# A change to a kernel

A Trainium2 kernel in raw Bass. Each change is traced through the code before it is run; then its result is given, and at the end why.

## The inputs

From the reference program:

~~~python
D_MODEL = 1024
BATCH = 1
SEQ = 256
DEPTH = 2
CHUNK = 64
N_A_LAYERS = DEPTH // 2
N_B_LAYERS = DEPTH - N_A_LAYERS
N_DENSE_LAYERS = (DEPTH + 1) // 2
N_MOE_LAYERS = DEPTH // 2
A_HEADS = 8
A_HEAD_DIM = D_MODEL // A_HEADS
A_WIDTH = A_HEADS * A_HEAD_DIM
A_CONV = 4
A_IN_COLS = 4 * A_WIDTH + 2 * A_HEADS
B_Q_HEADS = 16
B_KV_HEADS = 4
B_HEAD_DIM = 64
B_GROUP = B_Q_HEADS // B_KV_HEADS
WINDOW = 128
WINDOW_CHUNKS = WINDOW // CHUNK
BAND = (WINDOW_CHUNKS + 1) * CHUNK
REL_BUCKETS = 32
REL_MAX_DIST = 128
D_FF = 2816
N_EXPERTS = 8
TOP_K = 2
D_FF_EXPERT = 3584
MOE_BLOCK = 256
EPS = 1e-6
kernel_name = "hybrid_yoco_deltanet_swa_sink_moe"
_drawn_inputs = setup_inputs
def setup_inputs(seed: int = 0) -> dict:
    key = jax.random.key(seed)
    ks = iter(jax.random.split(key, 32))
    f32 = jnp.float32
    def nrm(shape, scale):
        return jax.random.normal(next(ks), shape, f32) * scale
    def gain(shape):
        return 1.0 + nrm(shape, 0.02)
    dt = jnp.exp(jax.random.uniform(next(ks), (N_A_LAYERS, A_HEADS), f32,
                                    math.log(1e-3), math.log(1e-1)))
    return {
        "x": nrm((BATCH, SEQ, D_MODEL), 1.0),
        "attn_norm_w": gain((DEPTH, D_MODEL)),
        "ffn_norm_w": gain((DEPTH, D_MODEL)),
        "a_w_in": nrm((N_A_LAYERS, D_MODEL, A_IN_COLS), D_MODEL ** -0.5),
        "a_conv_w": nrm((N_A_LAYERS, A_CONV, 3 * A_WIDTH), A_CONV ** -0.5),
        "a_a_log": jnp.log(jax.random.uniform(next(ks), (N_A_LAYERS, A_HEADS), f32, 1.0, 16.0)),
        "a_dt_bias": dt + jnp.log(-jnp.expm1(-dt)),
        "a_onorm_w": gain((N_A_LAYERS, A_HEAD_DIM)),
        "a_w_out": nrm((N_A_LAYERS, A_WIDTH, D_MODEL), A_WIDTH ** -0.5),
        "kv_norm_w": gain((D_MODEL,)),
        "w_kv": nrm((D_MODEL, 2 * B_KV_HEADS * B_HEAD_DIM), D_MODEL ** -0.5),
        "b_w_q": nrm((N_B_LAYERS, D_MODEL, B_Q_HEADS * B_HEAD_DIM), D_MODEL ** -0.5),
        "b_sinks": nrm((N_B_LAYERS, B_Q_HEADS), 0.5),
        "b_w_o": nrm((N_B_LAYERS, B_Q_HEADS * B_HEAD_DIM, D_MODEL), (B_Q_HEADS * B_HEAD_DIM) ** -0.5),
        "rel_bias": nrm((REL_BUCKETS, B_Q_HEADS), 0.5),
        "ffn_w_gate": nrm((N_DENSE_LAYERS, D_MODEL, D_FF), D_MODEL ** -0.5),
        "ffn_w_up": nrm((N_DENSE_LAYERS, D_MODEL, D_FF), D_MODEL ** -0.5),
        "ffn_w_down": nrm((N_DENSE_LAYERS, D_FF, D_MODEL), D_FF ** -0.5),
        "moe_router": nrm((N_MOE_LAYERS, D_MODEL, N_EXPERTS), D_MODEL ** -0.5),
        "moe_w_gate": nrm((N_MOE_LAYERS, N_EXPERTS, D_MODEL, D_FF_EXPERT), D_MODEL ** -0.5),
        "moe_w_up": nrm((N_MOE_LAYERS, N_EXPERTS, D_MODEL, D_FF_EXPERT), D_MODEL ** -0.5),
        "moe_w_down": nrm((N_MOE_LAYERS, N_EXPERTS, D_FF_EXPERT, D_MODEL), D_FF_EXPERT ** -0.5),
        "final_norm_w": gain((D_MODEL,)),
    }
def setup_inputs(seed=0):
    import zlib
    import numpy as np
    out = dict(_drawn_inputs(seed))
    spreads = {}
    factors = {'kv_norm_w': 4.477, 'b_sinks': 40.213, 'final_norm_w': 7.971}
    for name, (base, spread) in spreads.items():
        noise = np.random.default_rng([zlib.crc32(name.encode()), seed]).standard_normal(out[name].shape)
        drawn = base * np.exp(spread * noise) if base else spread * noise
        out[name] = __import__('jax').numpy.asarray(drawn.astype(out[name].dtype))
    for name, factor in factors.items():
        out[name] = (out[name] * factor).astype(out[name].dtype)
    return out
~~~

## The kernel

This version passes the check below. Parts that the changes do not touch are left out, as marked.

~~~python
import math
from contextlib import ExitStack
import numpy as np
import concourse.bass as bass
from concourse import mybir
F32 = mybir.dt.float32
F32R = mybir.dt.float32r
I32 = mybir.dt.int32
U32 = mybir.dt.uint32
ALU = mybir.AluOpType
ACT = mybir.ActivationFunctionType
AX = mybir.AxisListType
P = 128
T, D = 256, 1024
NT, KT = T // P, D // P
C = 64
NC = T // C
H, DH = 8, 128
NU = NT * H
CONV = 4
QH, KVH, HD = 16, 4, 64
PAIRS = QH // 2
BAND = 3 * C
BUCKETS, MAX_DIST = 32, 128
RELS = BAND + C - 1
FF, FS = 2816, 256
# ... lines 27 to 32 stand in the diff
EPS = 1e-6
LEVELS = 6
def bucket_table():
    rel = np.arange(RELS) - (2 * C + C - 1)
    nb = BUCKETS // 2
    exact = nb // 2
    dist = np.abs(rel)
# ... lines 40 to 44 left out
def constants():
# ... lines 46 to 60 left out
    add("later", same & (r[:, None] > r[None, :]))
# ... lines 62 to 79 left out
class Chain:
    def __init__(self, eng, sem):
        self.eng, self.sem, self.base, self.n = eng, sem, 0, 0
    def __call__(self, ins):
        self.n += 1
        ins.then_inc(self.sem, 1)
# ... lines 86 to 92 left out
def trunk(nc, ins, consts, cat, out):
    ctx = ExitStack()
    with ctx:
        def sb(name, shape, dt=F32):
            return ctx.enter_context(nc.sbuf_tensor(name, shape, dt))
        def sem(name):
            return ctx.enter_context(nc.semaphore(name))
        slot0 = -(-nc.sbuf_base // 64) * 64
        slot_space = sb("slot_space", [P, 3 * KT * 512 + 16])
        slot = [nc.alloc_sbuf_tensor_at(f"weights{k}", [P, KT * 512], F32, offset=slot0 + 4 * k * KT * 512)
# ... lines 103 to 106 left out
        xt = nc.alloc_sbuf_tensor_at("xt", [P, KT, T], F32, offset=xt0)
# ... lines 108 to 111 left out
        cst = sb("cst", [P, consts.shape[1]])
# ... lines 113 to 124 left out
        qhi = [rounded(f"qkv_hi{k}", 4096, ws0 + 4 * o_) for k, o_ in enumerate((11776, 16896))]
        qlo = [rounded(f"qkv_lo{k}", 4096, slot0 + 4 * k * KT * 512) for k in range(3)]
        x0h = rounded("qkv_x_hi", KT * T, ws0 + 4 * 24064)
        x0l = rounded("qkv_x_lo", KT * T, xn0)
# ... lines 129 to 134 left out
        bank = [ctx.enter_context(nc.psum_tensor(f"bank{k}", [P, 512], F32)) for k in range(8)]
        bias_rows = nc.dram_tensor("bias_rows", (QH, RELS + 1), F32, kind="Internal")
        def K(name):
            o, n = cat[name]
            return cst[:, o:o + n]
        def view(t, off, *dims):
            n = 1
            for d in dims:
                n *= d
            v = t[:, off:off + n]
            if len(dims) == 2:
                return v.rearrange("p (a b) -> p a b", b=dims[1])
            if len(dims) == 3:
                return v.rearrange("p (a b c) -> p a b c", b=dims[1], c=dims[2])
            return v
# ... lines 150 to 153 left out
        g8 = [view(s, 0, KT, 512) for s in slot]
        d4 = [view(s, 0, 4, D) for s in slot]
        kq = view(ws, 0, 2, H, T)
        vT = view(ws, 4096, H, T)
        conv = view(ws, 6144, 2, T)
        sq = view(ws, 6656, 2, H, T)
# ... lines 160 to 168 left out
        lgtri = view(ws, 20992, NU, C)
# ... lines 170 to 172 left out
        dec = view(ws, 23040, NU, C)
# ... lines 174 to 199 left out
        cw = view(sm, 24, CONV * 24)
# ... lines 201 to 241 left out
        half = view(sm, 694, 2)
# ... lines 243 to 247 left out
        loaded = [sem(f"loaded{k}") for k in range(3)]
        s_ss, s_rstd, s_xn, s_tp = sem("s_ss"), sem("s_rstd"), sem("s_xn"), sem("s_tp")
        s_xta, s_xtv = sem("s_xta"), sem("s_xtv")
        s_xth, s_xtl = sem("s_xth"), sem("s_xtl")
        q_hi, q_lo, q_lop, s_x0h, s_x0l = (sem(n) for n in ("q_hi", "q_lo", "q_lop", "s_x0h", "s_x0l"))
        s_h = sem("s_h")
# ... lines 254 to 260 stand in the diff
        s_gc, s_eg = sem("s_gc"), sem("s_eg")
        s_sq, s_sumsq, s_ssq, s_rkq = sem("s_sq"), sem("s_sumsq"), sem("s_ssq"), sem("s_rkq")
        s_brk, s_bme, s_egq, s_xg = sem("s_brk"), sem("s_bme"), sem("s_egq"), sem("s_xg")
        s_cwin, s_tlin, s_cst2, s_bexp = sem("s_cwin"), sem("s_tlin"), sem("s_cst2"), sem("s_bexp")
        s_lgtri, s_decmm, s_dec, s_bmm = sem("s_lgtri"), sem("s_decmm"), sem("s_dec"), sem("s_bmm")
        s_dbeta, s_gram, s_U = sem("s_dbeta"), sem("s_gram"), sem("s_U")
# ... lines 267 to 294 left out
        w_in, conv_w = ins["a_w_in"], ins["a_conv_w"]
        NATIVE = {0: 0, 2: 1, 3: 2, 4: 3}
        first_gate = view(slot[1], KT * FS, KT, FS)
        class Mlp:
            def __init__(self, g, u, t, d, act, hid, hT, hTl, first, cols):
                self.g, self.u, self.t, self.d, self.act, self.hid, self.hT, self.hTl = g, u, t, d, act, hid, hT, hTl
                self.first, self.cols = first, cols
# ... lines 302 to 306 left out
        def cols(w, c0, n):
            return w[:, c0:c0 + n].rearrange("(k p) n -> p k n", p=P)
        @block.sync
        def _(sp):
            sp.dma_start(h[:, :, :], ins["x"][0].rearrange("(t p) d -> p t d", p=P)).then_inc(s_x, 16)
            def load(k, dst, src, free=None, count=0):
                if free is not None:
                    sp.wait_ge(free, count)
# ... lines 315 to 321 stand in the diff
                    load(c % 3, g8[c % 3], cols(w, c0, 512), s_proj, 4 * (c - 3) + 4)
                else:
                    load(c % 3, g8[c % 3], cols(w, c0, 512), s_gate_mm, 2)
            wg, wu, wd = ins["ffn_w_gate"][0], ins["ffn_w_up"][0], ins["ffn_w_down"][0]
            gf = [view(s, 0, KT, FS) for s in slot]
            df = view(slot[2], 0, 2, D)
# ... lines 328 to 341 left out
            load(0, g8[0], cols(ins["w_kv"], 0, 512), w_lo[0], 2 * NF)
            load(1, g8[1], cols(ins["b_w_q"][0], 0, 512), w_lo[1], 2 * NF)
            load(2, g8[2], cols(ins["b_w_q"][0], 512, 512), w_lo[2], 2 * NF)
            mg, mu, md = ins["moe_w_gate"][0], ins["moe_w_up"][0], ins["moe_w_down"][0]
            sp.wait_ge(f_g, NF)
            sp.dma_start(view(first_chunk, 0, KT, ES), cols(mg[0], 0, ES)).then_inc(s_first, 16)
            load(0, g8[0], cols(ins["b_w_o"][0], 0, 512), s_vmm2, 1)
            load(1, g8[1], cols(ins["b_w_o"][0], 512, 512), s_qmm, 2)
            load(2, d4[2], md[0][0:ES, :].rearrange("(k p) n -> p k n", p=P), s_qmm, 4)
            load(0, g8[0], cols(mg[0], ES, ES), s_aw, 3)
            load(1, g8[1], cols(mu[0], 0, ES), s_aw, 4)
            load(1, g8[1], cols(mu[0], ES, ES), w_lo[1], 2 * NF + 2)
            sp.wait_ge(s_items, 1)
            n_more = sp.value_load(n_item[0:1, 0:1], min_val=E - 1, max_val=ITEMS - 1)
            def e_load(i, e, e1, last):
                def gu(k, w, x, f, s):
                    load(k, g8[k], w[bass.ds(x, 1), :, bass.ds(f * ES, ES)].rearrange("e (k p) n -> p (e k) n", p=P),
# ... lines 359 to 367 left out
                if not last:
# ... lines 369 to 371 left out
                if not last:
# ... lines 373 to 388 left out
        def _(pool):
            link = Chain(pool, pch)
            pool.dma_start(alog, ins["a_a_log"][0:1, :].to_broadcast([P, H])).then_inc(s_small, 16)
            pool.dma_start(dtb, ins["a_dt_bias"][0:1, :].to_broadcast([P, H])).then_inc(s_small, 16)
            pool.dma_start(onrow, ins["a_onorm_w"][0:1, :].to_broadcast([P, DH])).then_inc(s_small, 16)
            pool.dma_start(sinkrow, ins["b_sinks"][0:1, :].to_broadcast([P, QH])).then_inc(s_small, 16)
            pool.dma_start(relb[0:BUCKETS, :], ins["rel_bias"]).then_inc(s_relb, 16)
            def rstd(dst, src, n, sem_out, inv):
                link(pool.tensor_scalar(src, src, inv, EPS, ALU.mult, ALU.add))
                pool.tensor_tensor(dst, src, n, ALU.pow).then_inc(sem_out, 1)
            half2 = K("minus_half")
            def norm_rstd(k):
                for t in range(NT):
                    pool.wait_ge(s_ss, 2 * k + t + 1)
                    rstd(rs[:, k, t:t + 1], ss[:, k, t:t + 1], half2[:, 0:1], s_rstd, 1.0 / D)
            pool.wait_ge(s_const, 16)
# ... lines 405 to 411 stand in the diff
            pool.wait_ge(s_ssq, 2)
            pool.tensor_tensor(rkq.rearrange("p a b -> p (a b)"), ssq.rearrange("p a b -> p (a b)"), half2,
                               ALU.pow).then_inc(s_rkq, 1)
            pool.wait_ge(s_brk, 1)
            pool.tensor_tensor(dbeta, many(K("eye64"), NU), wide(brk, C), ALU.mult).then_inc(s_dbeta, 1)
            pool.wait_ge(s_rkq, 1)
            pool.tensor_tensor(drq, many(K("eye64"), NU), wide(rkq[:, 1, :], C), ALU.mult).then_inc(s_dbeta, 1)
            pool.dma_start(router[:, :, :], ins["moe_router"][0].rearrange("(k p) n -> p k n", p=P)).then_inc(s_router, 16)
# ... lines 420 to 439 left out
        def _(act):
            link = Chain(act, ach)
            names = [ins["attn_norm_w"][0:1, :], ins["ffn_norm_w"][0:1, :], None,
                     ins["attn_norm_w"][1:2, :], ins["ffn_norm_w"][1:2, :], None]
            names[2] = ins["kv_norm_w"].rearrange("(a n) -> a n", a=1)
            names[5] = ins["final_norm_w"].rearrange("(a n) -> a n", a=1)
            def row_load(k):
                if k >= 2:
                    act.wait_ge(s_xn, 2 * (k - 2) + 2)
                act.dma_start(rows[k % 2][:, :], names[k].to_broadcast([P, D])).then_inc(s_row[k % 2], 16)
            def squares(k, h_done=None, base=0, tiles=range(NT)):
                for t in tiles:
                    if h_done is not None:
                        act.wait_ge(h_done, base + 2 * t + 2)
                    act.activation(xt_junk, h[:, t, :], ACT.Square, accum_out=ss[:, k, t:t + 1]).then_inc(s_ss, 1)
                    if t == 0:
                        act.wait_ge(s_ss, 2 * k + 1)
            def turned(k, groups=range(4)):
                if k not in NATIVE:
                    for g in groups:
                        t, q = divmod(g, 2)
                        act.wait_ge(s_tp, 4 * k + g + 1)
                        act.activation(view(xth, 0, KT, T)[:, 4 * q:4 * q + 4, t * P:(t + 1) * P],
                                       bank[6 + q][:, :].rearrange("p (a b) -> p a b", b=P),
                                       ACT.Copy).then_inc(s_xth, 1)
                    return
                for g in (0, 2):
                    act.wait_ge(s_tp, 4 * k + g + 1)
                    act.activation(xt[:, 0:4, (g // 2) * P:(g // 2 + 1) * P],
                                   bank[6][:, :].rearrange("p (a b) -> p a b", b=P), ACT.Copy).then_inc(s_xta, 1)
            xt_junk = view(ws, 0, D)
            n0 = cat["minus_half"][0] + cat["minus_half"][1]
            act.dma_start(cst[:, 0:n0], consts[:, 0:n0]).then_inc(s_const, 16)
            row_load(0)
            act.dma_start(convrow[0:96, :], conv_w[0].rearrange("j (t c) -> (j t) c", c=P)).then_inc(s_cwin, 16)
# ... lines 475 to 503 stand in the diff
            act.wait_ge(s_small, 16 * 4)
            act.activation(alog, alog, ACT.Exp).then_inc(s_soft, 1)
# ... lines 506 to 527 stand in the diff
                               bank[[4, 6][n % 2]][:, :], ACT.Silu).then_inc(s_gate, 1)
            for lv in range(1, LEVELS):
                for g in range(2):
                    n = 2 * lv + g
                    act.wait_ge(s_X, n + 1)
                    act.activation(xs[:, g * 8:(g + 1) * 8, :], bank[g][:, :].rearrange("p (a b) -> p a b", b=C),
                                   ACT.Copy).then_inc(s_xs, 1)
            for g in range(2):
                act.wait_ge(s_wmm, g + 1)
                for par in range(2):
                    act.activation(wT[:, 8 * g:8 * g + 8, par, :], bank[2 + par][:, :].rearrange("p (a b) -> p a b", b=C),
                                   ACT.Copy).then_inc(s_w, 1)
            for n in range(NC):
                t, par = divmod(n, 2)
                r = slice(par * C, par * C + C)
# ... lines 543 to 547 left out
                for hh in range(H):
                    un = t * H + hh
                    a = act.activation(o2[r, hh, :], bank[2 + hh // 4][r, (hh % 4) * DH:(hh % 4 + 1) * DH],
                                       ACT.Copy, scale=egq[r, un:un + 1])
                a.then_inc(s_o1, 1)
            for g in range(4):
                act.wait_ge(s_otp, g + 1)
                act.activation(xt[:, 4 * (g % 2):4 * (g % 2) + 4, (g // 2) * P:(g // 2 + 1) * P],
                               bank[(5, 7, 0, 1)[g]][:, :].rearrange("p (a b) -> p a b", b=P),
                               ACT.Copy).then_inc(s_ot, 1)
            def w_round(m, k, s, freed=None, count=0):
                n = m.cols // 2
                seen = {0: PRE[0], 1: PRE[1], 2: PRE[2]}[k] if m is ffn else PRE_M[k]
                act.wait_ge(loaded[k], s * 16 + 16 * (seen + 1))
                if freed is not None:
                    act.wait_ge(freed, count)
                for j in range(2):
                    act.activation(whi[k][:, j * n:(j + 1) * n], slot[k][:, j * n:(j + 1) * n],
                                   ACT.Copy).then_inc(w_hi[k], 1)
            w_round(ffn, 1, 0)
            act.wait_ge(s_first_f, 16)
            for j in range(2):
                act.activation(view(whi[0], 1024 * j, 4, FS), first_gate[:, 4 * j:4 * j + 4, :],
                               ACT.Copy).then_inc(w_hi[0], 1)
# ... lines 572 to 576 left out
            def silu(m, s, first=False):
# ... lines 578 to 580 left out
                act.activation(act_h, bank[0][:, :], ACT.Silu).then_inc(m.act, 1)
            def hid_round(m, s):
                act.wait_ge(m.t, s + 1)
                act.activation(hTh[:, :], bank[2][:, :], ACT.Copy).then_inc(m.hT, 1)
# ... lines 585 to 607 left out
            act.activation(kN.rearrange("p a b -> p (a b)"), bank[0][:, :], ACT.Copy).then_inc(s_kT, 1)
# ... lines 609 to 620 left out
            for g in range(4):
                act.wait_ge(s_qmm, g + 1)
                act.activation(qT2[:, 2 * g:2 * g + 2, :], bank[3 + g % 2][:, :].rearrange("p (a b) -> p a b", b=T),
                               ACT.Copy, scale=HD ** -0.5).then_inc(s_qT, 1)
# ... lines 625 to 630 left out
            for n in range(NC):
                for g in range(PAIRS // 2):
# ... lines 633 to 638 left out
                    src = bank[6 + m % 2][:, :].rearrange("p (a b) -> p a b", b=P)
                    dst = pT[m % 2]
                    if nk == 1 or w == P:
                        act.activation(dst[0:w, 0:2 * nk, :], src[0:w, 0:2 * nk, :], ACT.Copy).then_inc(s_pTc, 2)
                    else:
                        act.activation(dst[:, 0:2, :], src[:, 0:2, :], ACT.Copy).then_inc(s_pTc, 1)
                        act.activation(dst[0:w, 2:4, :], src[0:w, 2:4, :], ACT.Copy).then_inc(s_pTc, 1)
            act.wait_ge(s_first, 16)
            for j in range(2):
                w_ = slice(2048 * j, 2048 * j + 2048)
                act.activation(whi[0][:, w_], first_chunk[:, w_], ACT.Copy).then_inc(w_hi[0], 1)
# ... lines 650 to 654 left out
            def gathered(n):
                for q in range(2):
                    act.wait_ge(m_gath, n * 2 + (q + 1))
                    act.activation(xeh[:, q * 512:(q + 1) * 512], bank[5 + q][:, :], ACT.Copy).then_inc(m_X, 1)
            def turned_back(i):
                act.wait_ge(m_Pt, i + 1)
                act.activation(PT, bank[7][:, 0:T], ACT.Copy).then_inc(m_PT, 1)
            def out_half(i):
                act.wait_ge(m_d, i * NE + NE)
                act.activation(ye[:, 0:512], bank[3][:, :], ACT.Copy).then_inc(m_y, 1)
            def e_pass(i, last):
# ... lines 666 to 670 left out
                rounds(moe, s0 + (NE - 1), extra=None if last else lambda: gathered(i + 1), more=not last, down=not last)
                if not last:
# ... lines 673 to 689 left out
        def _(dve):
# ... lines 691 to 700 left out
            def turned(k):
                for g in (1, 3):
                    dve.wait_ge(s_tp, 4 * k + g + 1)
                    dve.tensor_copy(xt[:, 4:8, (g // 2) * P:(g // 2 + 1) * P],
                                    bank[7][:, :].rearrange("p (a b) -> p a b", b=P)).then_inc(s_xtv, 1)
            norm_xn(0)
            turned(0)
# ... lines 708 to 719 stand in the diff
                                                  in1=dst[:, sh:T], op0=ALU.mult, op1=ALU.add)
                    if sh < CONV - 1:
# ... lines 722 to 738 stand in the diff
            dve.wait_ge(s_bexp, 1)
            dve.wait_ge(s_small, 16 * 4)
            tail = view(bank[5], 0, NT, 16)
            link(dve.tensor_tensor(spx, tail[:, :, 8:16], many(dtb, NT), ALU.add))
            spf, nxf, mxf, lgf = (v.rearrange("p a b -> p (a b)") for v in (spx, nx, mx, lg))
            dve.scalar_tensor_tensor(out=nxf, in0=spf, scalar=-1.0, in1=spf, op0=ALU.mult, op1=ALU.min).then_inc(s_nx, 1)
# ... lines 745 to 747 left out
            for ct in range(4, 6):
                convolve(ct)
# ... lines 750 to 754 left out
            dve.wait_ge(s_cst2, 16)
            dve.tensor_tensor(lgtri, many(K("tri"), NU), wide(lgf, C), ALU.mult).then_inc(s_lgtri, 1)
            for ct in range(6, 20):
                convolve(ct)
# ... lines 759 to 761 left out
            for ct in range(20, 21):
                convolve(ct)
# ... lines 764 to 770 left out
            for ct in range(21, 24):
                convolve(ct)
            for g in range(4):
                dve.wait_ge(s_kvt, g + 1)
                src = bank[[5, 7][g % 2]][:, :].rearrange("p (a b) -> p a b", b=DH)
                us = slice(4 * g, 4 * g + 4)
                link(dve.tensor_tensor(kb[:, us, :], src, wide(kbs[:, us], DH), ALU.mult))
                dve.tensor_tensor(kd[:, us, :], src, wide(kds[:, us], DH), ALU.mult).then_inc(s_kvs, 1)
            dve.wait_ge(s_dec, 2)
            link(dve.tensor_tensor(dec, dec, wide(rkq[:, 0, :], C), ALU.mult))
            link(dve.tensor_tensor(decs, dec, many(K("strict"), NU), ALU.mult))
            link(dve.tensor_tensor(dec, dec, many(K("tri"), NU), ALU.mult))
            for g in range(4):
                dve.wait_ge(s_bmm, g + 1)
                m_ = (decs if g < 2 else dec)[:, 8 * (g % 2):8 * (g % 2) + 8, :]
# ... lines 786 to 788 left out
            for b in range(4):
# ... lines 790 to 793 left out
                dve.tensor_tensor(aT[:, us, :], gr[:, :, 1, :], dec[:, us, :], ALU.mult).then_inc(s_U, 1)
# ... lines 795 to 802 left out
            for lv in range(LEVELS):
                for g in range(2):
# ... lines 805 to 807 left out
                    dve.tensor_tensor(um[:, us, :], U[:, us, :], many(K(f"level{lv}"), 8), ALU.mult).then_inc(s_um, 1)
                if lv == 0:
                    dve.wait_ge(s_um, 2)
                for g in range(2):
                    us = slice(8 * g, 8 * g + 8)
                    if lv == 0:
                        link(dve.tensor_tensor(tT[:, us, :], eye, um[:, us, :], ALU.subtract))
                        dve.wait_ge(s_X, g + 1)
                        dve.tensor_tensor(tm[:, us, :], eye, bank[g][:, :].rearrange("p (a b) -> p a b", b=C),
                                          ALU.subtract).then_inc(s_T, 1)
                    else:
# ... lines 819 to 824 left out
                        dve.tensor_tensor(t_, t_, half_cols(bank[[4, 6][g]][:, :].rearrange("p (a b) -> p a b", b=C),
                                                            lv, 1), ALU.subtract).then_inc(s_T, 1)
# ... lines 827 to 842 left out
            for n in range(NC):
# ... lines 844 to 848 left out
                for q in range(2):
                    dve.tensor_tensor(vnew[r, 4 * q:4 * q + 4, :], u[r, t * H + 4 * q:t * H + 4 * q + 4, :],
                                      bank[q][r, :].rearrange("p (a b) -> p a b", b=DH), ALU.subtract).then_inc(s_v, 1)
                if n < NC - 1:
                    dve.wait_ge(s_smm, n + 1)
                    for hh in range(H):
                        c0 = 32 + 16 * par + t * H + hh
# ... lines 856 to 876 left out
            def add_h(t, sem_in, base, banks, first):
# ... lines 878 to 881 left out
                dve.wait_ge(s_h, first + 2 * t + 2)
            def w_rest(m, k, s):
                n = m.cols // 2
                for j in range(2):
                    dve.wait_ge(w_hi[k], s * 2 + (2 * m.first + j + 1))
                    c = slice(j * n, j * n + n)
                    dve.tensor_tensor(wlo[k][:, c], slot[k][:, c], whi[k][:, c].bitcast(F32),
                                      ALU.subtract).then_inc(w_lo[k], 1)
            def x_rest(t):
                for q in range(2):
                    dve.wait_ge(s_xth, 2 * t + q + 1)
                    v = lambda x: view(x, 0, KT, T)[:, 4 * q:4 * q + 4, t * P:(t + 1) * P]
                    dve.tensor_tensor(v(xtl), bank[6 + q][:, :].rearrange("p (a b) -> p a b", b=P),
                                      v(xth).bitcast(F32), ALU.subtract).then_inc(s_xtl, 1)
            w_rest(ffn, 1, 0)
            for j in range(2):
                dve.wait_ge(w_hi[0], j + 1)
                dve.tensor_tensor(view(wlo[0], 1024 * j, 4, FS), first_gate[:, 4 * j:4 * j + 4, :],
                                  view(whi[0], 1024 * j, 4, FS).bitcast(F32), ALU.subtract).then_inc(w_lo[0], 1)
# ... lines 901 to 912 left out
            def hid_rest(m, s):
                dve.wait_ge(m.hT, s + 1)
                dve.tensor_tensor(hTl[:, :], bank[2][:, :], hTh[:, :].bitcast(F32), ALU.subtract).then_inc(m.hTl, 1)
# ... lines 916 to 954 left out
            for n in range(NC):
# ... lines 956 to 974 left out
                dve.tensor_tensor(s_[:, :, k0:k1], s_[:, :, k0:k1], wide(mxa, L), ALU.subtract).then_inc(s_sub, 1)
# ... lines 976 to 991 left out
            for j in range(2):
                dve.wait_ge(w_hi[0], 2 * NF + j + 1)
                w_ = slice(2048 * j, 2048 * j + 2048)
                dve.tensor_tensor(wlo[0][:, w_], first_chunk[:, w_], whi[0][:, w_].bitcast(F32),
                                  ALU.subtract).then_inc(w_lo[0], 1)
# ... lines 997 to 1007 left out
            dve.tensor_tensor(gt[:, :, 1], top8[:, :, 1], top8[:, :, 0], ALU.subtract).then_inc(s_gd, 1)
# ... lines 1009 to 1023 left out
            for t in range(NT):
                dve.tensor_scalar(Pm[:, t, :], K("iota"), pos[:, t, 0:1], None, ALU.is_equal).then_inc(m_P, 1)
            def one_hot(n):
                link(dve.tensor_copy(posc, posi[:, :, bass.ds(n, 1)].rearrange("p a b -> p (a b)")))
                for t in range(NT):
                    dve.tensor_scalar(Pm[:, t, :], K("iota"), posc[:, t:t + 1], None, ALU.is_equal).then_inc(m_P, 1)
            def gathered(n):
                for q in range(2):
                    dve.wait_ge(m_X, n * 2 + (q + 1))
                    c = slice(q * 512, (q + 1) * 512)
                    dve.tensor_tensor(xel[:, c], bank[5 + q][:, :], xeh[:, c].bitcast(F32),
                                      ALU.subtract).then_inc(m_Xl, 1)
# ... lines 1036 to 1101 left out
        def _(pe):
            ident = K("ident")
            def turn(k, tiles=range(NT)):
                for t in tiles:
                    pe.wait_ge(s_xn, 2 * k + t + 1)
                    for q in range(2):
# ... lines 1108 to 1111 left out
                        for j in range(4):
                            kt = 4 * q + j
                            m = pe.transpose(bank[6 + q][:, j * P:(j + 1) * P], xn[:, t, kt * P:(kt + 1) * P], ident)
# ... lines 1115 to 1125 left out
            pe.transpose(bank[7][:, 0:96], convrow[0:96, :], ident[0:96, 0:96]).then_inc(s_cwt, 1)
            tail = view(bank[5], 0, NT, 16)
            pe.wait_ge(s_tlin, 16)
            for t in range(NT):
                for kt in range(KT):
                    m = pe.matmul(tail[:, t, :], xt[:, kt, t * P:(t + 1) * P], wtail[:, kt, :],
                                  start=kt == 0, stop=kt == KT - 1)
            m.then_inc(s_tail, 1)
            def product(dst, ah, al, bh, bl, start, stop):
# ... lines 1135 to 1161 stand in the diff
                    b = bank[[4, 6][t]]
                    if c == 7:
                        pe.wait_ge(s_gate, t + 1)
                    for kt in range(KT):
                        m = pe.matmul(b[:, :], xt[:, kt, t * P:(t + 1) * P], g8[c % 3][:, kt, :],
                                      start=kt == 0, stop=kt == KT - 1)
                    m.then_inc(s_gate_mm, 1)
            def token_major(src, g):
                for j in range(4):
                    t, hh = divmod(4 * g + j, H)
                    m = pe.transpose(bank[[5, 7][g % 2]][:, j * P:(j + 1) * P], src[:, hh, t * P:(t + 1) * P], ident)
# ... lines 1173 to 1177 left out
            pe.wait_ge(s_cst2, 16)
            gc = bank[7]
            pe.matmul(gc[:, 0:16], K("upto"), lgf, start=True, stop=True)
            pe.matmul(gc[:, 16:32], K("later"), lgf, start=True, stop=True)
            for par in range(2):
                m = pe.matmul(gc[:, 32 + 16 * par:48 + 16 * par], K(f"chunk{par}"), lgf, start=True, stop=True)
# ... lines 1184 to 1190 stand in the diff
            qkv(4)
            pe.wait_ge(s_sq, 2)
            for a_ in range(2):
                for un in range(NU):
                    t, hh = divmod(un, H)
                    m = pe.matmul(bank[4][:, a_ * NU + un:a_ * NU + un + 1], sq[:, a_, hh, t * P:(t + 1) * P],
                                  K("one"), start=True, stop=True)
            m.then_inc(s_sumsq, 1)
            pe.wait_ge(s_eg, 1)
            pe.wait_ge(s_nx, 1)
            for g in range(4):
                if g == 2:
                    qkv(5)
                if g >= 2:
                    pe.wait_ge(s_kvs, g - 1)
                token_major(kq[:, 0, :, :], g)
            pe.wait_ge(s_ssq, 2)
            for g in range(4):
                if g % 2 == 0:
# ... lines 1210 to 1212 left out
                pe.matmul(bank[[4, 6, 5, 7][g]][:, :], K("chunk_ones"),
                          (dbeta if g < 2 else drq)[:, 8 * (g % 2):8 * (g % 2) + 8, :].rearrange("p a b -> p (a b)"),
                          start=True, stop=True).then_inc(s_bmm, 1)
            pe.wait_ge(s_conv, 24)
            pe.wait_ge(s_dec, 2)
            for b in range(4):
                for j in range(4):
                    t, hh = divmod(4 * b + j, H)
                    for par in range(2):
                        tok = slice(t * P + par * C, t * P + par * C + C)
                        m = pe.matmul(view(bank[b], 0, 4, 2, C)[par * C:par * C + C, j, :, :], kq[:, 0, hh, tok],
                                      kq[:, :, hh, tok], start=True, stop=True)
# ... lines 1225 to 1227 left out
            pe.wait_ge(s_silu, 24)
            pe.wait_ge(s_bme, 4)
            for g in range(4):
# ... lines 1231 to 1234 left out
                token_major(vT, g)
            pe.wait_ge(s_gate, 4)
            pe.wait_ge(s_U, 4)
            for lv in range(LEVELS):
                for g in range(2):
# ... lines 1240 to 1242 left out
                    for j in range(8):
                        for par in range(2):
                            r = slice(par * C, par * C + C)
                            m = pe.matmul(bank[g][r, j * C:(j + 1) * C], um[r, 8 * g + j, :],
                                          tm[r, 8 * g + j, :] if lv else K("eye64")[r, :], start=True, stop=True)
# ... lines 1248 to 1325 left out
            def project(t, slots, counts, banks, done, halves=range(2)):
                for q in halves:
                    pe.wait_ge(loaded[slots[q]], 16 * counts[q])
# ... lines 1329 to 1346 left out
            def f_tile(k, s, t):
                wh, wl = view(whi[k], 0, KT, FS), view(wlo[k], 0, KT, FS)
# ... lines 1349 to 1366 left out
            def f_down(s, start, stop):
                pe.wait_ge(f_hTl, s + 1)
                pe.wait_ge(w_lo[2], s * 2 + 2)
                wh, wl = view(whi[2], 0, 2, D), view(wlo[2], 0, 2, D)
# ... lines 1371 to 1408 left out
            pe.wait_ge(loaded[0], 16 * (PRE_A[0] + 1))
# ... lines 1410 to 1425 left out
            for c in range(2):
                k = 1 + c
                pe.wait_ge(loaded[k], 16 * (PRE_A[k] + 1))
# ... lines 1429 to 1510 left out
            pe.matmul(bank[4][:, 16:24], K("ones"), sel[:, 1, :], start=False, stop=True).then_inc(s_posmm, 1)
            def gather(n):
                for q in range(2):
                    for j in range(4):
                        kt = 4 * q + j
# ... lines 1516 to 1534 left out
            def e_proj(k, s, done, free=None):
                if free is not None:
                    pe.wait_ge(free, s)
                wh, wl = view(whi[k], 0, KT, ES), view(wlo[k], 0, KT, ES)
                for kt in range(KT):
                    if kt % 4 == 0:
                        pe.wait_ge(w_lo[k], s * 2 + (2 * NF + kt // 4 + 1))
# ... lines 1542 to 1549 left out
            def e_down(s, start, stop):
                pe.wait_ge(m_hTl, s + 1)
                wh, wl = view(whi[2], 0, 4, D), view(wlo[2], 0, 4, D)
# ... lines 1553 to 1567 left out
            def e_pass(i, last):
# ... lines 1569 to 1572 left out
                def ahead():
# ... lines 1574 to 1600 left out
def kernel(**inputs):
# ... lines 1602 to 1611 left out
    consts = nc.dram_tensor("in_consts", table.shape, F32, kind="ExternalInput").ap()
# ... lines 1613 to 1615 left out
~~~

## The check

Each version is built for the chip and then run in the instruction-level simulator with its race detector on. The run must end, and the outputs must be finite and agree with the reference within bounds. A version can fail by a data race, a semaphore race, a deadlock, NaN or inf, wrong values, a read of memory that it has not written, or a refusal by the build. The simulator fills memory that was never written with NaN and refuses most reads of bytes that still belong to an earlier tile.

## Change 1, to the kernel above

~~~diff
--- before.py
+++ after.py
@@ -27,6 +27,7 @@
 E, TOPK = 8, 2
 FE, ES = 3584, 512
 NF, NE = FF // FS, FE // ES
+COLS = [2, 3, 0, 1, 4, 5, 6, 7]
 BLOCK = 128
 OVER = TOPK * T // (BLOCK + 1)
 ITEMS = E + OVER
@@ -254,7 +255,7 @@
         w_hi = [sem(f"w_hi{k}") for k in range(3)]
         w_lo = [sem(f"w_lo{k}") for k in range(3)]
         pch, ach, vch = sem("pool_chain"), sem("act_chain"), sem("dve_chain")
-        s_cwt, s_cw = sem("s_cwt"), sem("s_cw")
+        s_cwt, s_cw, s_tap = sem("s_cwt"), sem("s_cw"), sem("s_tap")
         s_proj, s_conv, s_silu = sem("s_proj"), sem("s_conv"), sem("s_silu")
         s_gate_mm, s_gate = sem("s_gate_mm"), sem("s_gate")
         s_tail, s_nx, s_soft, s_lg = (sem(n) for n in ("s_tail", "s_nx", "s_soft", "s_lg"))
@@ -315,7 +316,7 @@
                 sp.dma_start(dst, src).then_inc(loaded[k], 16)
             sp.wait_ge(s_const, 16)
             for c in range(10):
-                w, c0 = (w_in[0], 512 * c) if c < 8 else (ins["a_w_out"][0], 512 * (c - 8))
+                w, c0 = (w_in[0], 512 * COLS[c]) if c < 8 else (ins["a_w_out"][0], 512 * (c - 8))
                 if c < 3:
                     load(c, g8[c], cols(w, c0, 512))
                 elif c < 9:
@@ -405,7 +406,7 @@
             norm_rstd(0)
             pool.memset(S, 0.0).then_inc(s_S, 1)
             for c in range(1, 6):
-                pool.wait_ge(q_hi, 2 * c)
+                pool.wait_ge(q_hi, 2 * c + 2)
                 w_ = slice(2048, 4096)
                 pool.tensor_tensor(qlo[c % 3][:, w_], slot[c % 3][:, w_], qhi[(c + 1) % 2][:, w_].bitcast(F32),
                                    ALU.subtract).then_inc(q_lop, 1)
@@ -475,29 +476,43 @@
             act.dma_start(wtail, w_in[0][:, 4 * D:4 * D + 16].rearrange("(k p) n -> p k n", p=P)).then_inc(s_tlin, 16)
             act.wait_ge(s_x, 16)
             squares(0)
-            act.dma_start(cst[:, n0:], consts[:, n0:]).then_inc(s_cst2, 16)
-            row_load(1)
             turned(0)
             for t in range(NT):
                 act.wait_ge(s_xta, t + 1)
                 act.wait_ge(s_xtv, t + 1)
                 act.activation(view(x0h, 0, KT, T)[:, :, t * P:(t + 1) * P], xt[:, :, t * P:(t + 1) * P],
                                ACT.Copy).then_inc(s_x0h, 1)
-            def q_round(c):
-                act.wait_ge(loaded[c % 3], 16 * (c // 3 + 1))
-                if c >= 3:
-                    act.wait_ge(s_proj, 4 * (c - 2) + 4)
-                for j in range(2):
-                    w_ = slice(2048 * j, 2048 * j + 2048)
-                    act.activation(qhi[(c + 1) % 2][:, w_], slot[c % 3][:, w_], ACT.Copy).then_inc(q_hi, 1)
-            def conv_silu(ct):
-                if ct % 4 == 0 and ct < 20:
-                    q_round(ct // 4 + 1)
-                act.wait_ge(s_conv, ct + 1)
-                dst = kq[:, 1, ct, :] if ct < 8 else kq[:, 0, ct - 8, :] if ct < 16 else vT[:, ct - 16, :]
-                act.activation(dst, conv[:, ct % 2, :], ACT.Silu).then_inc(s_silu, 1)
-            for ct in range(4):
-                conv_silu(ct)
+            def q_round(c, j):
+                if j == 0:
+                    act.wait_ge(loaded[c % 3], 16 * (c // 3 + 1))
+                    if c >= 2:
+                        act.wait_ge(s_proj, 4 * (c - 2) + 4)
+                w_ = slice(2048 * j, 2048 * j + 2048)
+                act.activation(qhi[(c + 1) % 2][:, w_], slot[c % 3][:, w_], ACT.Copy).then_inc(q_hi, 1)
+            def conv_silu(n):
+                act.wait_ge(s_conv, n + 1)
+                dst = kq[:, 0, n, :] if n < 8 else kq[:, 1, n - 8, :] if n < 16 else vT[:, n - 16, :]
+                act.activation(dst, conv[:, n % 2, :], ACT.Silu).then_inc(s_silu, 1)
+            def first_tap(n):
+                c = n // 4 + 1
+                ahead = n % 4 == 0 and c < 6
+                if ahead:
+                    q_round(c, 0)
+                if n:
+                    conv_silu(n - 1)
+                if ahead:
+                    q_round(c, 1)
+                ct = 4 * COLS[n // 4] + n % 4
+                act.wait_ge(s_proj, n + 1)
+                act.activation(conv[:, n % 2, :], bank[n % 4][:, 0:T], ACT.Copy,
+                               scale=cw[:, 72 + ct:73 + ct]).then_inc(s_tap, 1)
+            for j in range(2):
+                q_round(0, j)
+            act.dma_start(cst[:, n0:], consts[:, n0:]).then_inc(s_cst2, 16)
+            row_load(1)
+            act.wait_ge(s_cw, 1)
+            for n in range(4):
+                first_tap(n)
             act.wait_ge(s_tail, 1)
             tail = view(bank[5], 0, NT, 16)
             act.activation(beta, tail[:, :, 0:8], ACT.Exp, scale=-1.0).then_inc(s_bexp, 1)
@@ -506,22 +521,21 @@
             act.wait_ge(s_nx, 1)
             link(act.activation(nx, nx, ACT.Exp))
             act.activation(nx, nx, ACT.Ln, bias=K("one")).then_inc(s_soft, 1)
-            for ct in range(4, 8):
-                conv_silu(ct)
+            for n in range(4, 8):
+                first_tap(n)
             act.wait_ge(s_gc, 1)
             act.activation(eg, bank[7][:, 0:64], ACT.Exp).then_inc(s_eg, 1)
             for g in range(2):
                 act.wait_ge(s_decmm, g + 1)
-                act.activation(dec[:, g * 8:(g + 1) * 8, :], bank[2 + g][:, :].rearrange("p (a b) -> p a b", b=C),
+                act.activation(dec[:, g * 8:(g + 1) * 8, :], bank[5 + g][:, :].rearrange("p (a b) -> p a b", b=C),
                                ACT.Exp).then_inc(s_dec, 1)
-            for a_ in (1, 0):
-                act.wait_ge(s_silu, 16 - 8 * a_)
-                act.activation(sq[:, a_, :, :], kq[:, a_, :, :], ACT.Square).then_inc(s_sq, 1)
-                if a_:
-                    for ct in range(8, 16):
-                        conv_silu(ct)
-            for ct in range(16, 24):
-                conv_silu(ct)
+            for n in range(8, 24):
+                first_tap(n)
+                if n in (8, 16):
+                    a_ = n // 8 - 1
+                    act.wait_ge(s_silu, n)
+                    act.activation(sq[:, a_, :, :], kq[:, a_, :, :], ACT.Square).then_inc(s_sq, 1)
+            conv_silu(23)
             for n in range(4):
                 act.wait_ge(s_gate_mm, n + 1)
                 act.activation(xn[:, n % 2, (n // 2) * 512:(n // 2 + 1) * 512],
@@ -708,12 +722,24 @@
             dve.wait_ge(s_cwt, 1)
             dve.tensor_copy(cw, bank[7][:, 0:96]).then_inc(s_cw, 1)
             dve.wait_ge(s_cw, 1)
-            def convolve(ct):
-                dve.wait_ge(s_proj, ct + 1)
-                if ct >= 2:
-                    dve.wait_ge(s_silu, ct - 1)
-                src, dst = bank[ct % 2], conv[:, ct % 2, :]
-                link(dve.tensor_scalar(dst, src[:, 0:T], cw[:, 72 + ct:73 + ct], None, ALU.mult))
+            for t in range(NT):
+                dve.wait_ge(s_x0h, t + 1)
+                v = lambda x: view(x, 0, KT, T)[:, :, t * P:(t + 1) * P]
+                dve.tensor_tensor(v(x0l), xt[:, :, t * P:(t + 1) * P], v(x0h).bitcast(F32),
+                                  ALU.subtract).then_inc(s_x0l, 1)
+            def q_rest(c, j):
+                dve.wait_ge(q_hi, 2 * c + j + 1)
+                w_ = slice(2048 * j, 2048 * j + 2048)
+                dve.tensor_tensor(qlo[c % 3][:, w_], slot[c % 3][:, w_], qhi[(c + 1) % 2][:, w_].bitcast(F32),
+                                  ALU.subtract).then_inc((q_lo, q_lop)[j], 1)
+            for j in range(2):
+                q_rest(0, j)
+            def convolve(n):
+                if n % 4 == 0 and n < 20:
+                    q_rest(n // 4 + 1, 0)
+                ct = 4 * COLS[n // 4] + n % 4
+                dve.wait_ge(s_tap, n + 1)
+                src, dst = bank[n % 4], conv[:, n % 2, :]
                 for sh in range(1, CONV):
                     w = (CONV - 1 - sh) * 24 + ct
                     i_ = dve.scalar_tensor_tensor(out=dst[:, sh:T], in0=src[:, 0:T - sh], scalar=cw[:, w:w + 1],
@@ -722,17 +748,6 @@
                         link(i_)
                     else:
                         i_.then_inc(s_conv, 1)
-                if ct == 0:
-                    for t in range(NT):
-                        dve.wait_ge(s_x0h, t + 1)
-                        v = lambda x: view(x, 0, KT, T)[:, :, t * P:(t + 1) * P]
-                        dve.tensor_tensor(v(x0l), xt[:, :, t * P:(t + 1) * P], v(x0h).bitcast(F32),
-                                          ALU.subtract).then_inc(s_x0l, 1)
-                if ct % 4 == 0 and ct < 20:
-                    c = ct // 4 + 1
-                    dve.wait_ge(q_hi, 2 * c - 1)
-                    dve.tensor_tensor(qlo[c % 3][:, 0:2048], slot[c % 3][:, 0:2048],
-                                      qhi[(c + 1) % 2][:, 0:2048].bitcast(F32), ALU.subtract).then_inc(q_lo, 1)
             for ct in range(4):
                 convolve(ct)
             bf = beta.rearrange("p a b -> p (a b)")
@@ -1135,27 +1150,29 @@
                 pe.matmul(dst, ah, bh, start=start, stop=False, skip_group_check=True)
                 pe.matmul(dst, ah, bl, start=False, stop=False, skip_group_check=True)
                 return pe.matmul(dst, al, bh, start=False, stop=stop, skip_group_check=True)
+            def qkv_tile(c, j, half):
+                wh, wl = view(qhi[(c + 1) % 2], 0, KT, 512), view(qlo[c % 3], 0, KT, 512)
+                xh_, xl_ = view(x0h, 0, KT, T), view(x0l, 0, KT, T)
+                col = slice(j * P, (j + 1) * P)
+                for kt in range(4 * half, 4 * half + 4):
+                    m = product(bank[j][:, 0:T], wh[:, kt, col], wl[:, kt, col], xh_[:, kt, :], xl_[:, kt, :],
+                                kt == 0, kt == KT - 1)
+                if half:
+                    m.then_inc(s_proj, 1)
             def qkv(c):
-                if c:
+                if c == 0:
                     pe.wait_ge(s_x0l, 2)
-                    pe.wait_ge(q_lo, c)
-                    pe.wait_ge(q_lop, c)
-                else:
-                    pe.wait_ge(loaded[c % 3], 16 * (c // 3 + 1))
+                    for half in range(2):
+                        pe.wait_ge((q_lo, q_lop)[half], 1)
+                        for j in range(4):
+                            qkv_tile(0, j, half)
+                    return
                 for j in range(4):
-                    ct = 4 * c + j
-                    if ct >= 2:
-                        pe.wait_ge(s_conv, ct - 1)
-                    col = slice(j * P, (j + 1) * P)
-                    for kt in range(KT):
-                        dst, first, last = bank[ct % 2][:, 0:T], kt == 0, kt == KT - 1
-                        if c:
-                            wh, wl = view(qhi[(c + 1) % 2], 0, KT, 512), view(qlo[c % 3], 0, KT, 512)
-                            m = product(dst, wh[:, kt, col], wl[:, kt, col], view(x0h, 0, KT, T)[:, kt, :],
-                                        view(x0l, 0, KT, T)[:, kt, :], first, last)
-                        else:
-                            m = pe.matmul(dst, g8[c % 3][:, kt, col], xt[:, kt, :], start=first, stop=last)
-                    m.then_inc(s_proj, 1)
+                    pe.wait_ge(s_conv, 4 * (c - 1) + j + 1)
+                    for half in range(2):
+                        if j == 0:
+                            pe.wait_ge((q_lo, q_lop)[half], c + 1)
+                        qkv_tile(c, j, half)
             def gate(c):
                 pe.wait_ge(loaded[c % 3], 16 * (c // 3 + 1))
                 for t in range(NT):
@@ -1184,7 +1201,7 @@
             m.then_inc(s_gc, 1)
             pe.wait_ge(s_lgtri, 1)
             for g in range(2):
-                pe.matmul(bank[2 + g][:, :], K("later"), lgtri[:, 8 * g:8 * g + 8, :].rearrange("p a b -> p (a b)"),
+                pe.matmul(bank[5 + g][:, :], K("later"), lgtri[:, 8 * g:8 * g + 8, :].rearrange("p a b -> p (a b)"),
                           start=True, stop=True).then_inc(s_decmm, 1)
             qkv(2)
             qkv(3)
~~~

### Trace

1. Hunks in order. (a) `COLS = [2, 3, 0, 1, 4, 5, 6, 7]`. (b) new semaphore `s_tap`. (c) SP loads chunk `c` from columns `512 * COLS[c]`. (d) Pool waits `q_hi` at `2 * c + 2` for c in 1..5. (e) ACT: `q_round(c, j)` by halves and for c=0 too, `first_tap` writing `conv` from `bank[n % 4]`, later DMAs of `cst` and row 1. (f) ACT: dec exp reads banks 5, 6; `sq` order changes. (g) DVE: `x0l` moved ahead, `q_rest` writes `qlo` and increments `q_lo` or `q_lop`, `convolve` keeps taps 1..3. (h) those DVE blocks go from inside `convolve`. (i) PE: `qkv_tile`, chunk 0 split in halves over banks 0..3. (j) PE: decay matmuls go to banks 5, 6.

2. Column order. n=0 gives ct = 4*2+0 = 8, columns from 1024, destination `kq[:, 0, 0, :]`; formerly ct=8 went to `kq[:, 0, ct - 8, :]`. n=8 gives ct=0, destination `kq[:, 1, 0, :]`, as ct=0 before. n=16 and n=23 give ct=16 and 23, into `vT`. Taps use `72 + ct` and `(CONV - 1 - sh) * 24 + ct`, both with the permuted ct. Values agree. Chunks 6 and 7 are unpermuted.

3. Loads. Slot 0 is reloaded for c=3 after `s_proj` 4, which is chunk 0's last tile; c=5 after 12; c=8 after 24. `s_proj` still rises in n order: 1..4 in chunk 0's half 1, then one per tile. The last half of slot data is consumed before each reload.

4. `conv` buffers on ACT. May tap(2) overwrite `conv[0]` while silu(0) reads it? `first_tap(2)` first runs `conv_silu(1)`, waiting `s_conv` 2. DVE's convolve(1) waited `s_tap` 2, from tap(1), which ACT issued after silu(0). The Trainium skill's PSUM page states that ScalarE's queue is strict FIFO, and the kernel itself counts `o2` with one increment on the last of eight activations. So silu(0) is done. The same chain holds for n=12 (through `s_conv` 12) and n=23. The DVE chain inside convolve keeps `link`, and its first step takes the ACT-written `dst` behind `dve.wait_ge(s_tap, n + 1)`.

5. PSUM banks 0..3. ACT reads `bank[n % 4]` after `s_proj` n+1; DVE reads it after `s_tap` n+1, so the two never overlap. PE rewrites bank j for chunk c after `s_conv` 4*(c-1)+j+1: c=1, j=0 waits 1; c=5, j=3 waits 20. Chunk 0 opens four groups, one per bank, each with one start at kt=0 and stop at kt=7; a start clears bits only in its own bank. Half 1 continues with start false. The sums hold.

6. Banks 5 and 6 for the decay. Bank 5 held `tail`: ACT's beta read precedes `s_bexp`, DVE waits that, reads `tail`, then gives `s_lgtri`, which PE waits. Bank 6 held the transposes, read before `s_xta`; ACT's x0h and DVE's x0l follow, and `pe.wait_ge(s_x0l, 2)` closes it. Next writer of bank 5 is `token_major(kq[:, 0, :, :], 0)`. PE has waited `s_sq` 2, whose ACT instruction follows the dec reads in FIFO order. Closed. The waits of lines 1210-1212 are not printed, but `s_sq` already covers bank 6 there.

7. `sq`. n=8: `first_tap(8)` includes silu(7), so `s_silu` reaches 8 and `kq[:, 0]` is full. n=16 likewise fills `kq[:, 1]`. PE needs `s_sq` 2, which needs `s_proj` 17, the first tile of qkv(4), already issued. Gram waits `s_conv` 24, behind tap(23), behind silu(22): both `kq` halves are written.

8. Progress at the start. ACT: x0h, q_round(0,0), q_round(0,1), wait `s_cw`, q_round(1,0), q_round(1,1), wait `s_proj` 1. PE: wait `s_x0l` 2, `q_lo` 1, `q_lop` 1. DVE provides all three before convolve(0). Later: q_round(2,0) waits `s_proj` 4, DVE's q_rest(2,0) at n=4 waits `q_hi` 5, Pool waits 6, PE's qkv(2) waits `q_lo` 3 and `q_lop` 3. No cycle in the printed lines. `qhi[1]` is rewritten for c=2 only after `s_proj` 4. Whether anything else occupies `ws` words 16896..20991 this early is in omitted lines; that point stays open.

9. `q_hi` counts: chunk c ends at 2c+2; Pool's new count matches, and DVE's `2 * c + j + 1` does too. `q_hi` has ACT as sole incrementer.

10. `q_lop` incrementers. DVE's q_rest(0,1) carries `.then_inc((q_lo, q_lop)[j], 1)` with j=1, so DVE raises `q_lop`. Pool's loop raises the same semaphore for c=1. Can Pool's c=1 increment come before DVE's c=0 one? Pool waits only `q_hi` 4. ACT reaches 4 after q_round(1,1), whose waits are `loaded[1]` 16 and the earlier `s_cw` 1; for c=1 the clause `if c >= 2` skips the `s_proj` wait. `s_cw` is raised by DVE before x0l and before either q_rest(0, j). Pool's earlier waits concern `s_ss` and constants. So nothing puts DVE's q_rest(0,1) before Pool's first subtraction.

11. Consequence: PE's `pe.wait_ge((q_lo, q_lop)[half], 1)` with half=1 can be met by either engine's increment. If Pool's comes first, PE reads `qlo[0][:, 2048:4096]` while DVE still has to write it in place. Does some other PE wait cover that? `q_lo` 1 comes from q_rest(0,0), which precedes q_rest(0,1) on DVE; `s_x0l` 2 is earlier still. Neither does. The later wait for 2 needs both increments, so only the first is ambiguous.

12. Likely timing: two ACT rounds of 2048 columns take about 1.9 us each, a fp32 DVE subtraction about 2.3 us. DVE would end chunk 0 near 6.5 us after the start of rounding, Pool would start near 7.6 us. The usual schedule gives right numbers; the missing order shows only to a check of happens-before.

13. Weighing. Columns, taps, banks, `conv` reuse and progress close. The defect is `q_lop` with two unordered incrementers and a threshold of 1. The semaphore ambiguity is primary; the unordered read of `qlo[0]` is its consequence and ranks behind. The forecast is a semaphore race at PE's first wait on `q_lop`.

Verdict before the run: it fails with a semaphore race (chance of passing: 7 in 100).

### Result

The version failed with a semaphore race.

~~~text
SemaphoreRace: PE (I-2630) waits for semaphore $119 q_lop >= 1, which can be met by DVE (I-1240) (incremented it to 1) and also by Pool (I-394) (incremented it to 2): on hardware the wait may pass after either.
~~~

## Trying a fix

Steps 10 and 11 found this: DVE (I-1240) and Pool (I-394) are the two unordered raisers of `q_lop`, and PE (I-2630) is `qkv(0)`'s wait for 1. A repair can put Pool's first increment behind DVE's; a Pool wait for `q_lop` at `c` keeps every existing count.

~~~diff
--- before.py
+++ after.py
@@ -408,4 +408,5 @@
             for c in range(1, 6):
                 pool.wait_ge(q_hi, 2 * c + 2)
+                pool.wait_ge(q_lop, c)
                 w_ = slice(2048, 4096)
                 pool.tensor_tensor(qlo[c % 3][:, w_], slot[c % 3][:, w_], qhi[(c + 1) % 2][:, w_].bitcast(F32),
~~~

At `c` = 1 only DVE's increment can meet the new wait, so Pool's follows it and PE's threshold of 1 means that DVE finished. For later `c` the total before Pool's turn is exactly `c`, so the wait ends. DVE's `q_rest(0, 1)` needs nothing from this Pool loop, so no cycle appears. The main remaining risk is an early use, in left-out lines, of the bytes under `qhi[1]`. Chance of passing: 85 in 100.

The patched version passed the check.

The pass confirms the order on `q_lop`; the patched version was not run on a chip. The patch cures the fault: at `c` = 1 Pool cannot increment before DVE's `q_rest(0, 1)`. For `c` of 2 to 5 the wait adds only Pool's own order. It forbids Pool's first subtraction to overlap that DVE half, an order that their data does not require. Such an order is not the only possible repair: a semaphore of its own for DVE's `q_rest(0, 1)`, with PE's counts changed to match, would also leave `q_lop` to one engine. The risk under `qhi[1]`, resting on left-out lines, did not show.

## Why change 1 failed

For a wait for at least a count, an uncounted increment is safe if ordered after the wait or after the counted increments; Pool's was ordered after neither. The simulator's race detector applies that rule. Before the change, DVE alone raised `q_lo` and Pool alone `q_lop`. A chip on which Pool finished first would let PE read `qlo[0][:, 2048:4096]` before DVE's subtraction, giving wrong sums.

The trace in hindsight. The forecast was right, and steps 10 and 11 decided it.

Step 12's durations are estimates, and no run on a chip tests them. Step 8 left open what else occupies the `ws` words under `qhi[1]`; the patched version keeps that placement and passes, which settles it for the simulator only.

To carry over. When work on one semaphore is split so that a second engine also increments it, check for each threshold that every increment it does not count is ordered after the wait, or after the increments that it counts. Look especially where a condition such as `if c >= 2` lets the first trips skip the wait that orders later ones.
